# A change to a kernel

A Trainium2 kernel in raw Bass. Each change is traced through the code before it is run; then its result is given, and at the end why.

## The inputs

From the reference program:

~~~python
D_MODEL = 1024
BATCH = 1
SEQ = 256
DEPTH = 1
DEC_BATCH = 8
DEC_SEQ = 1
PAST_LEN = 2048
PAGE_SIZE = 128
CONV_DIM = D_MODEL
CONV_W = 3
HEAD_DIM = 64
N_HEADS = D_MODEL // HEAD_DIM
N_KV = max(N_HEADS // 8, 1)
GROUP = N_HEADS // N_KV
WINDOW = 128
ATTN_BLOCK = 128
ATTN_SCALE = HEAD_DIM ** -0.5
N_BUCKETS = 32
MAX_DISTANCE = 128
NEG_INF = -1e30
N_EXPERTS = 32
TOP_K = 4
D_EXPERT = D_MODEL
SWIGLU_ALPHA = 1.702
SWIGLU_LIMIT = 7.0
MOE_BLOCK = 128
EPS = 1e-5
IN_SPLITS = (CONV_DIM, CONV_DIM, CONV_DIM, N_HEADS * HEAD_DIM, N_KV * HEAD_DIM, N_KV * HEAD_DIM, D_MODEL, D_MODEL)
IN_DIM = sum(IN_SPLITS)
kernel_name = 'hybrid_shortconv_swa_moe_step'
_drawn_inputs = setup_inputs
def setup_inputs(seed: int = 0) -> dict:
    key = jax.random.key(seed)
    ks = jax.random.split(key, 24)
    def nrm(k, shape, s):
        return jax.random.normal(k, shape, jnp.float32) * s
    win_buf = min(WINDOW, PAST_LEN)
    return {
        'x_prompt': nrm(ks[0], (BATCH, SEQ, D_MODEL), 1.0),
        'x_sample': nrm(ks[1], (DEC_BATCH, DEC_SEQ, D_MODEL), 1.0),
        'state_conv': nrm(ks[2], (DEPTH, DEC_BATCH, CONV_W - 1, CONV_DIM), 1.0),
        'cache_k_win': nrm(ks[3], (DEPTH, DEC_BATCH, win_buf, N_KV, HEAD_DIM), 1.0),
        'cache_v_win': nrm(ks[4], (DEPTH, DEC_BATCH, win_buf, N_KV, HEAD_DIM), 1.0),
        'rel_bias': nrm(ks[5], (N_BUCKETS, N_HEADS), 0.5),
        'attn_norm_w': 1.0 + nrm(ks[6], (DEPTH, D_MODEL), 0.01),
        'w_in': nrm(ks[7], (DEPTH, D_MODEL, IN_DIM), D_MODEL ** -0.5),
        'conv_w': nrm(ks[8], (DEPTH, CONV_W, CONV_DIM), CONV_W ** -0.5),
        'q_norm_w': 1.0 + nrm(ks[9], (DEPTH, HEAD_DIM), 0.01),
        'k_norm_w': 1.0 + nrm(ks[10], (DEPTH, HEAD_DIM), 0.01),
        'sinks': nrm(ks[11], (DEPTH, N_HEADS), 0.5),
        'w_out': nrm(ks[12], (DEPTH, D_MODEL, D_MODEL), D_MODEL ** -0.5),
        'ffn_norm_w': 1.0 + nrm(ks[13], (DEPTH, D_MODEL), 0.01),
        'w_router': nrm(ks[14], (DEPTH, D_MODEL, N_EXPERTS), D_MODEL ** -0.5),
        'b_router': nrm(ks[15], (DEPTH, N_EXPERTS), 0.01),
        'w_up': nrm(ks[16], (DEPTH, N_EXPERTS, D_MODEL, 2 * D_EXPERT), D_MODEL ** -0.5),
        'b_up': nrm(ks[17], (DEPTH, N_EXPERTS, 2 * D_EXPERT), 0.01),
        'w_down': nrm(ks[18], (DEPTH, N_EXPERTS, D_EXPERT, D_MODEL), D_EXPERT ** -0.5),
        'b_down': nrm(ks[19], (DEPTH, N_EXPERTS, D_MODEL), 0.01),
    }
def setup_inputs(seed=0):
    import zlib
    import numpy as np
    out = dict(_drawn_inputs(seed))
    spreads = {}
    factors = {'q_norm_w': 8.0,
     'k_norm_w': 4.485,
     'sinks': 41.36,
     'b_up': 8.0,
     'b_down': 8.0,
     'b_router': 2.928}
    for name, (base, spread) in spreads.items():
        noise = np.random.default_rng([zlib.crc32(name.encode()), seed]).standard_normal(out[name].shape)
        drawn = base * np.exp(spread * noise) if base else spread * noise
        out[name] = __import__('jax').numpy.asarray(drawn.astype(out[name].dtype))
    for name, factor in factors.items():
        out[name] = (out[name] * factor).astype(out[name].dtype)
    return out
~~~

## The kernel

This version passes the check below. Parts that the changes do not touch are left out, as marked.

~~~python
from contextlib import ExitStack
import numpy as np
import concourse.bass as bass
from concourse import mybir
from concourse.alu_op_type import AluOpType as ALU
F32 = mybir.dt.float32
BF16 = mybir.dt.bfloat16
I32 = mybir.dt.int32
ACT = mybir.ActivationFunctionType
AX = mybir.AxisListType
D = 1024
SEQ, DEC = 256, 8
NT = SEQ + DEC
KT = D // 128
HD, NKV, GROUP = 64, 2, 8
NH = NKV * GROUP
WIN = 128
NBUCKET, MAXDIST = 32, 128
NE, TOPK = 32, 4
FF = 1024
EPS = 1e-5
NEG = -1e30
ALPHA, LIMIT = 1.702, 7.0
TOK = [(0, 128), (128, 128), (256, DEC)]
CAP = 64
# ... lines 26 to 28 left out
SLOT = 4096
# ... lines 30 to 51 left out
C_ID, C_BLK, C_TRI, C_ONE, C_IOTA, C_BUCKET, C_SEL, C_HEAD, C_N = 0, 128, 256, 384, 512, 577, 705, 739, 867
# ... lines 53 to 75 left out
    for c, (kind, half) in enumerate(groups):
# ... lines 77 to 82 left out
def plan():
    after = {n: [] for n in range(len(TILES))}
# ... lines 85 to 94 left out
    after[9].append(("cache_cols", 1))
    for u in range(len(UNITS)):
# ... lines 97 to 110 stand in the diff
    return steps
STEPS = plan()
COLS_FIRST = next(a for what, a in STEPS if what == "h_cols")
# ... lines 114 to 125 stand in the diff
PAIR_FILLS = 10
REGATHER = 4
OUTPUTS = [(0, 0), (1, 0), (0, 1), (1, 1)]
BY_ACT = ("cg", "gc", "ga")
# ... lines 130 to 136 stand in the diff
    def next(self):
        self.n = self.n + 1
        return self.n
def build(nc, x_prompt, x_sample, state_conv, cache_k, cache_v, rel_bias, attn_norm_w, w_in, conv_w, q_norm_w,
          k_norm_w, sinks, w_out, ffn_norm_w, w_router, b_router, w_up, b_up, w_down, b_down, consts,
          y_prompt, y_sample, conv_prompt, k_prompt, v_prompt, conv_sample, k_sample, v_sample):
    with ExitStack() as ctx:
        def sb(name, shape, dt=F32):
            return ctx.enter_context(nc.sbuf_tensor(name, shape, dt))
        def sem(name):
            return ctx.enter_context(nc.semaphore(name))
        ring = sb("ring", [128, SLOTS, SLOT])
        x = sb("x", [128, 3, D])
        hn = sb("hn", [128, 3, D])
        cst = sb("cst", [128, C_N])
        rows = sb("rows", [128, 128])
        cols = sb("cols", [128, V_N])
        rb = sb("rb", [NBUCKET, NH])
# ... lines 155 to 168 left out
        stat = sb("stat", [128, 64])
# ... lines 170 to 180 left out
        hT = one.take(KT * NT).rearrange("p (k n) -> p k n", k=KT)
# ... lines 182 to 186 left out
        qT = one.take(KT * NT).rearrange("p (k n) -> p k n", k=KT)
# ... lines 188 to 191 left out
        k_cache = ya.rearrange("p k n -> p (k n)")[:, 0:1024].rearrange("p (b f) -> p b f", b=DEC)
        v_cache = hn_flat[:, 1024:2048].rearrange("p (b f) -> p b f", b=DEC)
        k_cacheT = hn_flat[:, 2048:3072].rearrange("p (b s) -> p b s", b=DEC)
# ... lines 195 to 197 left out
        sprobT = sb("sprobT", [128, 128])
        xrow = conv_row
        xsT = hn[:, 2, :].rearrange("p (k s) -> p k s", k=KT)
# ... lines 201 to 218 left out
        sel = two.take(64).bitcast(BF16).rearrange("p (e s) -> p e s", e=2)
        NPOS = PASSES * NE + 2
        pick = late[:, 0:384].rearrange("p (m e s) -> p m e s", m=3, e=2)
# ... lines 222 to 224 left out
        s_parts = tmp[:].rearrange("p a n -> p (a n)")[:, 0:D // 2].bitcast(BF16)
# ... lines 226 to 228 left out
        s_pick = stab[:, 0:CAP].bitcast(BF16).rearrange("p (e s) -> p e s", e=2)
        lg = sb("lg", [128, 3, NE])
        mask = sb("mask", [128, 3, NE], BF16)
        count_w = sb("count_w", [128, 2, 128], BF16)
# ... lines 233 to 237 left out
        zeros = table.rearrange("p h s -> p (h s)")[:, 0:256].bitcast(BF16)
# ... lines 239 to 241 left out
        pA = ctx.enter_context(nc.psum_tensor("pA", [128, 2048], F32))
        pB = ctx.enter_context(nc.psum_tensor("pB", [128, 2, 512], F32))
        pM = ctx.enter_context(nc.psum_tensor("pM", [128, 2, 512], F32))
        rev_dram = nc.dram_tensor("rev_scratch", (NH, 3 * WIN), F32, kind="Internal")
# ... lines 246 to 251 stand in the diff
        ring_free = sem("ring_free")
        last_full = sem("last_full")
# ... lines 254 to 257 left out
        misc_full = sem("misc_full")
        misc_free = sem("misc_free")
# ... lines 260 to 264 left out
        norm_sq = sem("norm_sq")
        norm_in = sem("norm_in")
        norm_rt = sem("norm_rt")
# ... lines 268 to 273 stand in the diff
        sink_col_loaded = sem("sink_col_loaded")
        sq_ready = sem("sq_ready")
# ... lines 276 to 279 left out
        k_cache_loaded = sem("k_cache_loaded")
# ... lines 281 to 306 left out
        s_pick_ready = sem("s_pick_ready")
# ... lines 308 to 313 stand in the diff
        gpick_ready = sem("gpick_ready")
        sel_ready = sem("sel_ready")
# ... lines 316 to 323 left out
        y_ready_dve = sem("y_ready_dve")
# ... lines 325 to 330 stand in the diff
            if c == 0:
# ... lines 332 to 342 left out
        def _(sp):
            sp.dma_start(x[:, 0, :], x_prompt[0, 0:128, :]).then_inc(x_loaded[0], 16)
            sp.dma_start(x[0:DEC, 2, :], x_sample.rearrange("b t d -> (b t) d")).then_inc(x_loaded[2], 16)
# ... lines 346 to 352 stand in the diff
                if c < W_IN_CHUNKS:
# ... lines 354 to 359 left out
                for dst, src in parts:
                    sp.dma_start(dst, src).then_inc(ring_full[c % SLOTS], 16)
# ... lines 362 to 369 left out
            def pair(pairs2, odd, i, last=False):
                for j in range(PAIR_CHUNKS):
# ... lines 372 to 374 left out
                    if last and j == PAIR_CHUNKS - 1:
                        half = SLOT // 2
# ... lines 377 to 404 left out
            def store(fills):
# ... lines 406 to 410 left out
                sp.dma_start(y_sample.rearrange("b t d -> (b t) d"), xs_row).then_inc(final_stored, 16)
            store(PRE_FILLS + PAIR_FILLS * (PAIRS - 1) + 1)
            sp.wait_ge(flag_ready, 1)
            over = sp.value_load(flag[0:1, 0:1], min_val=0, max_val=1)
            sp.wait_ge(final_stored, 80)
            with sp.If(over > 0):
# ... lines 417 to 420 left out
                store(PRE_FILLS + PAIR_FILLS * PAIRS * PASSES - 5)
                sp.wait_ge(final_stored, 160)
        @block.gpsimd
# ... lines 424 to 432 stand in the diff
                           ffn_norm_w.rearrange("(j p r) -> p j r", p=128, r=UP_ROWS)).then_inc(fnorm_loaded, 16)
            pool.wait_ge(rev_stored, 16)
            def load_table(t0):
                for kv in range(NKV):
                    h0 = kv * GROUP + t0
                    src = bass.AP(rev_dram, h0 * 3 * WIN, [[1, 128], [3 * WIN, 4], [1, 2 * WIN]])
                    pool.dma_start(table[:, 4 * kv:4 * kv + 4, :], src).then_inc(table_loaded, 16)
            load_table(0)
            pool.wait_ge(misc_free, FILL["h_cols", 0])
            pool.dma_start(v_cache, cache_v.rearrange("b s h d -> s b (h d)")).then_inc(v_cache_loaded, 16)
            pool.dma_start(conv_sample[0, :, 0, :], state_conv[:, 1, :]).then_inc(stored, 16)
            pool.dma_start(k_sample[0, :, 0:WIN - 1].rearrange("b s h d -> b (s h d)"),
                           cache_k[:, 1:WIN].rearrange("b s h d -> b (s h d)")).then_inc(stored, 16)
# ... lines 446 to 452 left out
            pool.wait_ge(misc_free, FILL["k_rows", 0])
# ... lines 454 to 457 left out
            pool.wait_ge(misc_free, FILL["conv_rows", 1])
            pool.dma_start(conv_prompt[0, 0], conv_row[0:2, :]).then_inc(stored, 16)
            pool.dma_start(conv_sample[0, :, 1, :], conv_row[2:2 + DEC, :]).then_inc(stored, 16)
            pool.wait_ge(misc_free, FILL["values", 3])
# ... lines 462 to 464 left out
            pool.wait_ge(stored, 16 * 8)
# ... lines 466 to 475 stand in the diff
            nc.scalar.activation(hn[:, 0, :], x[:, 0, :], ACT.Square, accum_out=stat[:, 0:1]).then_inc(norm_sq, 1)
            act.wait_ge(norm_in, 1)
            nc.scalar.activation(stat[:, 4:6], stat[:, 4:6], ACT.Sqrt).then_inc(norm_rt, 1)
            act.wait_ge(norm_inv, 1)
            nc.scalar.activation(hn[:, 1, :], x[:, 1, :], ACT.Copy, scale=stat[:, 9:10]).then_inc(h1_ready, 1)
            act.wait_ge(x_loaded[2], 16)
            nc.scalar.activation(hn[0:DEC, 2, :], x[0:DEC, 2, :], ACT.Square,
# ... lines 483 to 488 stand in the diff
                              bass.AP(sinks.tensor, sinks.offset + kv * GROUP, [[0, 128], [1, GROUP]])).then_inc(sink_loaded, 16)
            sigs = 0
            for what, a in STEPS:
                if what == "square_in":
                    act.wait_ge(tile_free_dve, 1 if a == 0 else a + 2)
                    if a >= 2:
                        act.wait_ge(misc_free, FILL["square", a - 2])
                    src = kT if a == 0 else qT[:, a - 1, :]
                    nc.scalar.activation(tmp[:, a % 2, :], src, ACT.Square).then_inc(sq_ready, 1)
                elif what == "qknorm":
                    act.wait_ge(misc_free, FILL["square", a])
# ... lines 500 to 548 left out
            for what, a in BRANCH:
                if what == "out":
                    a, half = a
# ... lines 552 to 558 left out
                    if h == 1:
                        ins.then_inc(norm_sq, 1)
                elif what == "rms":
                    r = TOK[a][1]
                    norms += 1
                    act.wait_ge(norm_in, 2 + norms)
                    nc.scalar.activation(stat[0:r, 8 + a:9 + a], stat[0:r, 8 + a:9 + a], ACT.Sqrt).then_inc(norm_rt, 1)
                    act.wait_ge(rms_ready, norms)
                    nc.scalar.activation(hn[0:r, a, :], x[0:r, a, :], ACT.Copy,
                                         scale=stat[0:r, 12 + a:13 + a]).then_inc(hn_ready, 1)
            for n, a in enumerate((2, 0, 1)):
                r = TOK[a][1]
# ... lines 571 to 576 stand in the diff
                    nc.scalar.activation(sig[:, e, :], glu[:, e, :], ACT.Sigmoid, scale=ALPHA).then_inc(sig_ready, 1)
                    if e == 0:
                        act.wait_ge(aT_full, 2 * g + 1)
                        nc.scalar.activation(aT[:, 0].rearrange("p r s -> p (r s)"), pA[:, 0:512], ACT.Copy).then_inc(aT_ready, 1)
                act.wait_ge(aT_full, 2 * g + 2)
                nc.scalar.activation(aT[:, 1].rearrange("p r s -> p (r s)"), pA[:, 1024:1536], ACT.Copy).then_inc(aT_ready, 1)
# ... lines 583 to 586 left out
                nc.scalar.activation(y_pair[64:128, 0:512], pB[0:64, 1, :], ACT.Copy).then_inc(y_ready, 1)
# ... lines 588 to 596 left out
        def _(dve):
            V = nc.vector
            step = Count(dve_step)
            def link(ins):
                ins.then_inc(dve_step, 1)
                dve.wait_ge(dve_step, step.next())
            misc = Count(misc_full)
            def misc_bank():
                n = misc.next()
                dve.wait_ge(misc_full, n)
                return pM[:, (n - 1) % 2, :]
            V.memset(zeros, 0.0).then_inc(warm_ready, 1)
# ... lines 609 to 615 left out
            link(V.scalar_tensor_tensor(out=hn[:, 1, :], in0=x[:, 1, :], scalar=1.0, in1=x[:, 1, :],
                                        op0=ALU.mult, op1=ALU.mult, accum_out=stat[:, 1:2]))
            dve.wait_ge(norm_sq, 1)
            V.tensor_scalar(stat[:, 4:6], stat[:, 0:2], 1.0 / D, EPS, ALU.mult, ALU.add).then_inc(norm_in, 1)
            dve.wait_ge(norm_rt, 1)
# ... lines 621 to 631 stand in the diff
                src = misc_bank()[:, 0:nk * r].rearrange("p (k n) -> p k n", k=nk)
                dst = hT[:, k0:k0 + nk, t0:t0 + r]
                if scale is None:
# ... lines 635 to 638 left out
            for what, a in STEPS:
                if what == "vectors":
                    V.tensor_copy(cols[:], misc_bank()[:, 0:V_N]).then_inc(misc_free, 1)
# ... lines 642 to 644 left out
                    V.tensor_copy(rev_down, rev_sb[:, 2 * WIN - 2:WIN - 2:-1]).then_inc(misc_free, 1)
                elif what == "h_cols":
# ... lines 647 to 652 stand in the diff
                    if kind in ("k", "q", "v"):
                        dve.wait_ge(tile_full, a + 1)
                        dst = {"k": kT, "v": vT, "q": qT[:, t, :]}[kind]
                        V.tensor_copy(dst, src).then_inc(tile_free_dve, 1)
                        if kind == "v":
                            dve.wait_ge(tile_free_dve, DVE_TILES[a] + 1)
                            V.tensor_copy(vR, vT[:, 0:SEQ][:, ::-1]).then_inc(v_turned, 1)
                    elif kind == "xin":
                        dve.wait_ge(tile_full, a + 1)
                        dve.wait_ge(tile_free_act, ACT_TILES[a])
                        V.tensor_tensor(cx[:, t, 2:], src, cx[:, t, 2:], ALU.mult).then_inc(tile_free_dve, 1)
# ... lines 664 to 761 left out
                elif what == "values":
                    q, t0 = UNITS[a]
                    b = misc_bank()
                    dst = ya[:].rearrange("p (kv j) n -> p kv j n", kv=NKV)
# ... lines 766 to 772 stand in the diff
                    dve.wait_ge(v_last_stored, 16)
                    V.scalar_tensor_tensor(out=sprob[:], in0=b[:, 0:128], scalar=HD ** -0.5, in1=stab[:],
                                           op0=ALU.mult, op1=ALU.add).then_inc(misc_free, 1)
# ... lines 776 to 779 left out
                    V.tensor_tensor(stat[:, 50:51], stat[:, 48:49], ssink[:], ALU.add).then_inc(sexp_in, 1)
                elif what == "s_norm":
# ... lines 782 to 784 left out
                    V.tensor_scalar(sprob[:], sprob[:], stat[:, 51:52], None, ALU.mult).then_inc(sprob_ready, 1)
# ... lines 786 to 801 left out
            V.tensor_copy(count_w[:].rearrange("p a n -> p (a n)"), cst[:, C_TRI:C_TRI + 256])
            dve.wait_ge(wr_loaded, 32)
            for k in range(KT):
                ins = V.tensor_scalar(w_router_sb[:, k, :], w_router_sb[:, k, :],
                                      cols[:, V_FNORM + k:V_FNORM + k + 1], None, ALU.mult)
            ins.then_inc(wr_ready, 1)
            def s_picks(place):
                iota = cst[0:96, C_IOTA:C_IOTA + CAP].unsqueeze(1)
                return V.tensor_tensor(s_pick[0:96], iota.to_broadcast([96, 2, CAP]),
                                       place.unsqueeze(2).to_broadcast([96, 2, CAP]), ALU.is_equal)
            fulls = norms = 0
            for what, a in BRANCH:
                if what == "out":
                    a, half = a
                    r = TOK[a][1]
                    for h in ((0, 1) if a == 2 else (half,)):
                        xs = x[0:r, a, 512 * h:512 * h + 512]
                        if a < 2:
# ... lines 820 to 822 left out
                            V.tensor_tensor(xs, pA[:, o:o + 512], xs, ALU.add).then_inc(x_added, 1)
# ... lines 824 to 843 left out
                elif what == "s_split":
# ... lines 845 to 850 left out
                    link(V.tensor_copy(s_parts[0:DEC], h_s))
                    link(V.tensor_tensor(r_s, h_s, s_parts[0:DEC], ALU.subtract))
                    link(V.tensor_copy(p_s, r_s))
                    V.tensor_copy(s_parts[32:32 + DEC], p_s)
                    link(V.tensor_tensor(r_s, r_s, p_s, ALU.subtract))
                    V.tensor_copy(s_parts[64:64 + DEC], r_s).then_inc(s_parts_ready, 1)
                elif what == "count":
                    b = misc_bank()
                    if a == 0:
                        V.scalar_tensor_tensor(out=t32[0:DEC, 2, :], in0=b[0:DEC, NE:2 * NE], scalar=1.0,
                                               in1=mask[0:DEC, 2, :], op0=ALU.add, op1=ALU.mult)
                    V.scalar_tensor_tensor(out=t32[:, a, :], in0=b[:, 0:NE], scalar=1.0, in1=mask[:, a, :],
                                           op0=ALU.add, op1=ALU.mult).then_inc(misc_free, 1)
                    dve.wait_ge(misc_free, misc.n)
                    if a == 0:
                        place = t32[:, 0, 0:2].unsqueeze(2).to_broadcast([128, 2, CAP])
                        V.tensor_tensor(pick[:, 0], cst[:, C_IOTA + 1:C_IOTA + 1 + CAP].unsqueeze(1)
                                        .to_broadcast([128, 2, CAP]), place, ALU.is_equal).then_inc(first_pick, 1)
# ... lines 869 to 872 left out
                elif what == "logits":
# ... lines 874 to 891 left out
                    V.tensor_tensor(c, c, e, ALU.add).then_inc(mask_ready, 1)
                    V.tensor_scalar(stat[rows_, 52 + a:53 + a], top8[rows_, a, 0:1], -1.0, None,
                                    ALU.mult).then_inc(ex_in, 1)
            dve.wait_ge(first_pick, 1)
            iota = cst[:, C_IOTA + 1:C_IOTA + 1 + CAP].unsqueeze(1)
            V.tensor_tensor(pick[:, 1], iota.to_broadcast([128, 2, CAP]),
                            t32[:, 1, 0:2].unsqueeze(2).to_broadcast([128, 2, CAP]), ALU.is_equal).then_inc(first_pick, 1)
            fw = fnorm[:].unsqueeze(2).to_broadcast([128, KT, 128])
            def gathered(half, b):
                return V.tensor_copy(xrow[:, 512 * half:512 * half + 512], b)
# ... lines 902 to 913 stand in the diff
                                       place.unsqueeze(3).to_broadcast([128, 3, 2, CAP]), ALU.is_equal)
            def select(i):
                return V.tensor_copy(sel[0:96], cst[0:96, C_SEL:C_SEL + NE + 2][:, bass.ds(i * 2, 2)].unsqueeze(2)
                                     .to_broadcast([96, 2, CAP])).then_inc(sel_ready, 1)
            select(0)
            V.tensor_tensor(pick[:, 2], iota.to_broadcast([128, 2, CAP]),
                            t32[:, 2, 0:2].unsqueeze(2).to_broadcast([128, 2, CAP]), ALU.is_equal).then_inc(pick_ready, 1)
            V.memset(pos[:, :, PASSES * NE:], -1.0)
            V.tensor_scalar(pos[:, :, 0:NE], t32[:], -1.0, None, ALU.add)
            for n, a in enumerate((2, 0, 1)):
                rows_ = slice(0, TOK[a][1])
# ... lines 925 to 931 left out
            for q in range(1, PASSES):
                V.tensor_scalar(pos[:, :, q * NE:(q + 1) * NE], t32[:], -1.0 - CAP * q, None, ALU.add)
                for j in range(3):
# ... lines 935 to 941 stand in the diff
            assert misc0 == PRE_FILLS, misc0
# ... lines 943 to 947 left out
                def link(ins):
                    nonlocal n
                    n += 1
                    ins.then_inc(dve_step, 1)
                    dve.wait_ge(dve_step, base + n)
# ... lines 953 to 1012 left out
        def _(pe):
            fills = Count(misc_full)
            def misc_bank():
                if fills.n >= 2:
                    pe.wait_ge(misc_free, fills.n - 1)
                return pM[:, (fills.next() - 1) % 2, :]
            def matmul(out, w, m, start=True, stop=True):
                return pe.matmul(out, w, m, start=start, stop=stop, skip_group_check=True)
            def tr(out, src):
                return pe.transpose(out, src, ident[0:src.shape[0], 0:src.shape[0]])
            def columns(n, src, b):
# ... lines 1024 to 1026 left out
                mms[-1].then_inc(misc_full, 1)
                return mms[0]
            def keep_busy(w, m, n):
# ... lines 1030 to 1049 stand in the diff
                    if j == 0:
                        pe.wait_ge(ring_full[c % SLOTS], filled(c))
                    if a == 0:
                        pe.wait_ge(misc_free, FILL["h_cols", 0])
# ... lines 1054 to 1132 left out
                elif what == "values":
# ... lines 1134 to 1136 left out
                    for kv in range(NKV):
                        for b in range(q + 1):
                            for odd in range(2):
                                mm = matmul(o[HD * odd:HD * odd + HD, 256 * kv:256 * kv + 256],
                                            v_row[:, b + 1 - q, HD * kv:HD * kv + HD],
                                            probT[:, b, 4 * kv + odd:4 * kv + 4:2, :],
# ... lines 1143 to 1153 stand in the diff
                    tr(b[:, 0:128], sprobT[:]).then_inc(misc_full, 1)
                elif what == "s_turn":
                    b = misc_bank()
                    pe.wait_ge(sprob_ready, 1)
                    tr(b[:, 0:128], sprob[:]).then_inc(misc_full, 1)
                elif what == "s_values":
                    b = misc_bank()
                    pe.wait_ge(misc_free, fills.n - 1)
# ... lines 1162 to 1171 left out
                elif what == "conv_rows":
# ... lines 1173 to 1176 left out
                    mm.then_inc(misc_full, 1)
            pe.wait_ge(probT_ready, len(UNITS))
            pe.wait_ge(tile_free_act, ACT_TILES[len(TILES)])
            def out_part(a, n, k0, k1):
                w = ring[:, (W_IN_CHUNKS + n) % SLOTS, :].rearrange("p (k n) -> p k n", k=KT)
                t0, r = TOK[a]
                o = 1024 * a + 512 * n
# ... lines 1184 to 1192 stand in the diff
                    t0, r = TOK[a]
                    w = [ring[:, (W_IN_CHUNKS + h) % SLOTS, :].rearrange("p (k n) -> p k n", k=KT) for h in range(2)]
# ... lines 1195 to 1213 left out
                elif what == "x_cols":
# ... lines 1215 to 1217 left out
                    if a in (2, 4):
                        mm.then_inc(ring_free, 1)
# ... lines 1220 to 1244 stand in the diff
                        pe.wait_ge(mask_ready, 2)
                        matmul(b[0:DEC, NE:2 * NE], count_w[0:DEC, 0, 0:DEC], mask[0:DEC, 2, :])
                    else:
                        pe.wait_ge(mask_ready, 3)
                    matmul(b[:, 0:NE], count_w[0:DEC, 1, :], mask[0:DEC, 2, :], stop=False)
# ... lines 1250 to 1263 stand in the diff
                    matmul(b[:], pick[:, m].rearrange("p e s -> p (e s)"), hn[:, m, f], start=(m == 0), stop=False)
                matmul(b[:], s_pick[0:96].rearrange("p e s -> p (e s)"),
                       s_parts[0:96, f], start=False).then_inc(misc_full, 1)
            def x_turn(b, half):
                for k in range(4 * half, 4 * half + 4):
                    f = 256 * (k // 2)
# ... lines 1270 to 1281 stand in the diff
                    pe.wait_ge(misc_free, PAIR_FILLS * g + (misc0 + k - 1))
                    return pM[:, (misc0 + k) % 2, :]
# ... lines 1284 to 1294 left out
                def up(e):
                    def add_bias(n):
                        for a in range(2):
                            o = 1024 * a + 512 * n
                            mm = matmul(out(a, n), sel[0:96, e, :], bias_up[0:96, o:o + 512], start=False, stop=(n == 1))
                        return mm
# ... lines 1301 to 1311 stand in the diff
                            for a in range(2):
                                o = 2048 * (k % UP_ROWS) + 1024 * a + 512 * n
                                mm = matmul(out(a, n), xsT[:, k, 64 * e:64 * e + 64], w[:, o:o + 512],
# ... lines 1315 to 1317 left out
                        if k == UP_ROWS - 1:
                            pe.wait_ge(sel_ready, g + 1)
# ... lines 1320 to 1327 left out
                def down(e):
# ... lines 1329 to 1341 left out
                    for a in range(2):
                        mm = matmul(pB[64 * a:64 * a + 64, e, :], sel[0:96, e, :], bias_down[0:96, 512 * a:512 * a + 512],
# ... lines 1344 to 1349 stand in the diff
                if not last:
# ... lines 1351 to 1359 left out
                mm.then_inc(misc_full, 1)
# ... lines 1361 to 1421 left out
~~~

## The check

Each version is built for the chip and then run in the instruction-level simulator with its race detector on. The run must end, and the outputs must be finite and agree with the reference within bounds. A version can fail by a data race, a semaphore race, a deadlock, NaN or inf, wrong values, a read of memory that it has not written, or a refusal by the build. The simulator fills memory that was never written with NaN and refuses most reads of bytes that still belong to an earlier tile.

## Change 1, to the kernel above

~~~diff
--- before.py
+++ after.py
@@ -97,14 +97,14 @@
         n = 13 + 7 * u
         for d, what in ((0, "scores"), (1, "bias"), (2, "exp"), (3, "norm"), (5, "turn"), (6, "values")):
             after[n + d].append((what, u))
-    for n, what, part in ((14, "s_scores", 0), (15, "s_scores", 1), (16, "s_bias", 0), (18, "s_norm", 0),
+    for n, what, part in ((15, "s_scores", 0), (16, "s_bias", 0), (18, "s_norm", 0),
                           (21, "s_turn", 0), (24, "s_values", 0), (31, "s_values", 1)):
         after[n].append((what, part))
     after[34].append(("conv_rows", 0))
     after[36].append(("conv_rows", 1))
     for n in range(SPLITS):
         after[42 + n].append(("split", n))
-    steps = [("vectors", 0), ("bias_table", 0)] + [("h_cols", n) for n in (1, 2, 3, 4, 0)]
+    steps = [("vectors", 0)] + [("h_cols", n) for n in (1, 2, 3, 4, 0)] + [("bias_table", 0)]
     for n in range(len(TILES)):
         steps.append(("tile", n))
         steps += after[n]
@@ -114,12 +114,12 @@
 COLS = [(2, 0, 8), (0, 0, 4), (0, 4, 4), (1, 0, 4), (1, 4, 4)]
 BRANCH = [("out", (2, 0)), ("out", (0, 0)), ("x_cols", 0), ("rms", 2), ("out", (0, 1)), ("x_cols", 1), ("logits", 2),
           ("s_split", 0), ("out", (1, 0)), ("x_cols", 2), ("rms", 0), ("part", (0, 3)), ("x_cols", 3), ("logits", 0),
-          ("part", (3, 6)), ("count", 0), ("part", (6, KT)), ("out", (1, 1)), ("x_cols", 4), ("rms", 1),
-          ("logits", 1), ("gather", 1), ("count", 1)]
+          ("part", (3, 6)), ("count", 0), ("part", (6, KT)), ("out", (1, 1)), ("ahead", 1), ("x_cols", 4),
+          ("rms", 1), ("logits", 1), ("gather", 1), ("count", 1)]
 FILLS_OF = {"tile": 0, "square_in": 0, "split": 0, "qknorm": 0, "scores": 0, "bias": 0, "exp": 0, "norm": 0, "turn": 0, "s_norm": 0, "out": 0, "rms": 0,
-            "s_split": 0, "part": 0, "gather": 0}
+            "s_split": 0, "part": 0, "ahead": 0, "gather": 0, "s_scores": 2}
 FILL, _n = {}, 0
-for _s in STEPS + BRANCH + [("x_turn", 0), ("x_turn", 1)]:
+for _s in STEPS + BRANCH + [("x_turn", n) for n in range(4)]:
     _n += FILLS_OF.get(_s[0], 1)
     FILL[_s] = _n
 PRE_FILLS = _n
@@ -130,7 +130,7 @@
 ACT_TILES = [sum(t[0] in BY_ACT for t in TILES[:n]) for n in range(len(TILES) + 1)]
 DVE_TILES = [sum(t[0] not in BY_ACT for t in TILES[:n]) for n in range(len(TILES) + 1)]
 XIN_END = [18, 34]
-VECS = 6
+VECS = 5
 class Count:
     def __init__(self, sem, base=0):
         self.sem, self.n = sem, base
@@ -246,6 +246,7 @@
         x_loaded = [sem(f"x_loaded{m}") for m in range(3)]
         consts_loaded = sem("consts_loaded")
         vecs_loaded = sem("vecs_loaded")
+        rb_loaded = sem("rb_loaded")
         fnorm_loaded = sem("fnorm_loaded")
         sink_loaded = sem("sink_loaded")
         ring_full = [sem(f"ring_full{s}") for s in range(KEPT)]
@@ -268,6 +269,7 @@
         norm_inv = sem("norm_inv")
         h_ready = sem("h_ready")
         h1_ready = sem("h1_ready")
+        h2_ready = sem("h2_ready")
         x_added = sem("x_added")
         rms_ready = sem("rms_ready")
         hn_ready = sem("hn_ready")
@@ -308,6 +310,7 @@
         first_pick = sem("first_pick")
         first_full = sem("first_full")
         first_rows = sem("first_rows")
+        first_rows_act = sem("first_rows_act")
         total_full = sem("total_full")
         flag_ready = sem("flag_ready")
         s_parts_ready = sem("s_parts_ready")
@@ -325,6 +328,8 @@
         stored = sem("stored")
         final_stored = sem("final_stored")
         w_router_sb = sb("w_router_sb", [128, KT, NE])
+        def first_xs(n):
+            return pB[:, n, 0:256] if n < 2 else pA[:, 512 * n:512 * n + 256]
         block = ctx.enter_context(nc.Block())
         def w_in_chunk(c):
             w = w_in.rearrange("(k p) n -> p k n", p=128)
@@ -346,7 +351,7 @@
             for row, src in ((V_QN, q_norm_w), (V_KN, k_norm_w)):
                 sp.dma_start(rows[row:row + 1, :].rearrange("a (h d) -> a h d", h=2),
                              bass.AP(src.tensor, src.offset, [[0, 1], [0, 2], [1, HD]])).then_inc(vecs_loaded, 16)
-            sp.dma_start(rb[:], rel_bias).then_inc(vecs_loaded, 16)
+            sp.dma_start(rb[:], rel_bias).then_inc(rb_loaded, 16)
             for c in range(FIRST_CHUNKS):
                 if c >= SLOTS:
                     sp.wait_ge(ring_free, c - SLOTS + 1)
@@ -424,9 +429,9 @@
         def _(pool):
             pool.dma_start(conv_row[0:2 * DEC, :],
                            state_conv.rearrange("b j d -> (b j) d")).then_inc(state_loaded, 16)
-            pool.dma_start(k_cache, cache_k.rearrange("b s h d -> s b (h d)")).then_inc(k_cache_loaded, 16)
             pool.wait_ge(misc_free, FILL["bias_table", 0])
             pool.dma_start(rev_dram[:, :], rev_sb).then_inc(rev_stored, 16)
+            pool.dma_start(k_cache, cache_k.rearrange("b s h d -> s b (h d)")).then_inc(k_cache_loaded, 16)
             pool.dma_start(w_router_sb[:], w_router.rearrange("(k p) e -> p k e", p=128)).then_inc(wr_loaded, 16)
             pool.dma_start(brouter[:], bass.AP(b_router.tensor, b_router.offset, [[0, 128], [1, NE]])).then_inc(wr_loaded, 16)
             pool.dma_start(fnorm[:].rearrange("p (j r) -> p j r", r=UP_ROWS),
@@ -466,10 +471,10 @@
         @block.scalar
         def _(act):
             act.dma_start(x[:, 1, :], x_prompt[0, 128:256, :]).then_inc(x_loaded[1], 16)
-            act.dma_start(cst[:], consts).then_inc(consts_loaded, 16)
             act.dma_start(rows[V_ANORM:V_ANORM + KT, :], attn_norm_w.rearrange("(k p) -> k p", p=128)).then_inc(vecs_loaded, 16)
             act.dma_start(rows[V_FNORM:V_FNORM + KT, :], ffn_norm_w.rearrange("(k p) -> k p", p=128)).then_inc(vecs_loaded, 16)
             act.dma_start(rows[V_CONV:V_CONV + 3 * KT, :], conv_w.rearrange("j (k p) -> (j k) p", p=128)).then_inc(vecs_loaded, 16)
+            act.dma_start(cst[:], consts).then_inc(consts_loaded, 16)
             act.wait_ge(cleared, 1)
             nc.scalar.activation(stat[:, 63:64], stat[:, 62:63], ACT.Sqrt)
             act.wait_ge(x_loaded[0], 16)
@@ -483,6 +488,8 @@
                                  accum_out=stat[0:DEC, 2:3]).then_inc(norm_sq, 1)
             act.wait_ge(norm_in, 2)
             nc.scalar.activation(stat[0:DEC, 6:7], stat[0:DEC, 6:7], ACT.Sqrt).then_inc(norm_rt, 1)
+            act.wait_ge(norm_inv, 2)
+            nc.scalar.activation(hn[0:DEC, 2, :], x[0:DEC, 2, :], ACT.Copy, scale=stat[0:DEC, 10:11]).then_inc(h2_ready, 1)
             act.dma_start(sink_col[:], sinks.rearrange("(h a) -> h a", a=1)).then_inc(sink_col_loaded, 16)
             for kv in range(NKV):
                 act.dma_start(sink[:, kv, :],
@@ -571,6 +578,10 @@
                 act.wait_ge(ex_in, n + 1)
                 nc.scalar.activation(gate[0:r, a, :], lg[0:r, a, :], ACT.Exp,
                                      bias=stat[0:r, 52 + a:53 + a]).then_inc(ex_out, 1)
+            for n in (1, 3):
+                act.wait_ge(first_full, n + 1)
+                f = slice(256 * n, 256 * n + 256)
+                nc.scalar.activation(xrow[:, f], first_xs(n), ACT.Copy).then_inc(first_rows_act, 1)
             def pair(g, i):
                 for e in range(2):
                     act.wait_ge(glu_ready, 2 * g + (e + 1))
@@ -621,11 +632,6 @@
             V.reciprocal(stat[:, 8:10], stat[:, 4:6]).then_inc(norm_inv, 1)
             dve.wait_ge(norm_inv, 1)
             V.tensor_scalar(hn[:, 0, :], x[:, 0, :], stat[:, 8:9], None, ALU.mult).then_inc(h_ready, 1)
-            dve.wait_ge(norm_sq, 2)
-            V.tensor_scalar(stat[0:DEC, 6:7], stat[0:DEC, 2:3], 1.0 / D, EPS, ALU.mult, ALU.add).then_inc(norm_in, 1)
-            dve.wait_ge(norm_rt, 2)
-            link(V.reciprocal(stat[0:DEC, 10:11], stat[0:DEC, 6:7]))
-            V.tensor_scalar(hn[0:DEC, 2, :], x[0:DEC, 2, :], stat[0:DEC, 10:11], None, ALU.mult).then_inc(h_ready, 1)
             def columns(n, scale):
                 m, k0, nk = COLS[n]
                 t0, r = TOK[m]
@@ -647,6 +653,13 @@
                     if a == COLS_FIRST:
                         dve.wait_ge(misc_free, 1)
                     columns(a, V_ANORM).then_inc(misc_free, 1)
+                    if a == 2:
+                        dve.wait_ge(norm_sq, 2)
+                        V.tensor_scalar(stat[0:DEC, 6:7], stat[0:DEC, 2:3], 1.0 / D, EPS, ALU.mult,
+                                        ALU.add).then_inc(norm_in, 1)
+                    elif a == 3:
+                        dve.wait_ge(norm_rt, 2)
+                        V.reciprocal(stat[0:DEC, 10:11], stat[0:DEC, 6:7]).then_inc(norm_inv, 1)
                 elif what == "tile":
                     kind, _, _, t = TILES[a]
                     src = pB[:, a % 2, 0:NT]
@@ -766,7 +779,8 @@
                     V.tensor_copy(dst[:, :, t0 // 2:t0 // 2 + 2, 128 * q:128 * q + 128],
                                   b.rearrange("p (kv j n) -> p kv j n", kv=NKV, j=2)).then_inc(misc_free, 1)
                 elif what == "s_scores":
-                    V.tensor_copy(sprobT[:, 64 * a:64 * a + 64], misc_bank()[:, 0:64]).then_inc(misc_free, 1)
+                    for kv in range(NKV):
+                        V.tensor_copy(sprobT[:, 64 * kv:64 * kv + 64], misc_bank()[:, 0:64]).then_inc(misc_free, 1)
                 elif what == "s_bias":
                     b = misc_bank()
                     dve.wait_ge(misc_free, FILL["sample_table", 0])
@@ -902,12 +916,15 @@
             def x_turned(half, b):
                 return V.tensor_tensor(xsT[:, 4 * half:4 * half + 4, :], b.rearrange("p (k s) -> p k s", k=4),
                                        fw[:, 4 * half:4 * half + 4, :], ALU.mult)
-            for half in range(2):
-                dve.wait_ge(first_full, half + 1)
-                gathered(half, pA[:, 512 * half:512 * half + 512]).then_inc(first_rows, 1)
-            dve.wait_ge(fnorm_loaded, 16)
-            for half in range(2):
-                x_turned(half, misc_bank()).then_inc(misc_free, 1)
+            for n in (0, 2):
+                dve.wait_ge(first_full, n + 1)
+                f = slice(256 * n, 256 * n + 256)
+                V.tensor_copy(xrow[:, f], first_xs(n)).then_inc(first_rows, 1)
+                if n == 0:
+                    dve.wait_ge(fnorm_loaded, 16)
+                for k in (n, n + 1):
+                    V.tensor_tensor(xsT[:, 2 * k:2 * k + 2, :], misc_bank()[:, 0:256].rearrange("p (k s) -> p k s", k=2),
+                                    fw[:, 2 * k:2 * k + 2, :], ALU.mult).then_inc(misc_free, 1)
             def picks(place, first):
                 iota = cst[:, C_IOTA + first:C_IOTA + first + CAP].unsqueeze(1).unsqueeze(1)
                 return V.tensor_tensor(pick, iota.to_broadcast([128, 3, 2, CAP]),
@@ -935,7 +952,7 @@
                     V.tensor_scalar(s_pos[32 * j:32 * j + DEC, q * NE:(q + 1) * NE], t32[0:DEC, 2, :], -1.0 - CAP * q, None,
                                     ALU.add)
             dve.wait_ge(total_full, 1)
-            link(V.tensor_reduce(stat[:, 60:61], pB[:, 1, 0:NE], AX.X, ALU.max))
+            link(V.tensor_reduce(stat[:, 60:61], pB[:, 0, 0:NE], AX.X, ALU.max))
             link(V.tensor_scalar(flag_f32[:], stat[0:1, 60:61], float(CAP), None, ALU.is_gt))
             V.tensor_copy(flag[0:1, 0:1], flag_f32[:]).then_inc(flag_ready, 1)
             misc0 = misc.n
@@ -1030,20 +1047,18 @@
                 for _ in range(n):
                     matmul(pB[:, 0, 0:m.shape[1]], w, m)
             pe.wait_ge(warm_ready, 1)
-            keep_busy(zeros[:, 0:128], zeros, 17)
+            keep_busy(zeros[:, 0:128], zeros, 24)
             pe.wait_ge(consts_loaded, 16)
             pe.wait_ge(vecs_loaded, 16 * VECS)
             for what, a in STEPS:
                 if what == "vectors":
                     tr(misc_bank()[:, 0:V_N], rows[0:V_N, :]).then_inc(misc_full, 1)
                 elif what == "bias_table":
+                    pe.wait_ge(rb_loaded, 16)
                     matmul(misc_bank()[0:NH, 0:128], rb[:], cst[0:NBUCKET, C_BUCKET:C_BUCKET + 128]).then_inc(misc_full, 1)
                 elif what == "h_cols":
                     b = misc_bank()
-                    if COLS[a][0] == 1:
-                        pe.wait_ge(h1_ready, 1)
-                    else:
-                        pe.wait_ge(h_ready, 1 if COLS[a][0] == 0 else 2)
+                    pe.wait_ge((h_ready, h1_ready, h2_ready)[COLS[a][0]], 1)
                     columns(a, hn, b)
                 elif what == "tile":
                     kind, c, j, t = TILES[a]
@@ -1143,11 +1158,13 @@
                                             start=(b == 0), stop=(b == q))
                     mm.then_inc(misc_full, 1)
                 elif what == "s_scores":
-                    b = misc_bank()
-                    s = slice(HD * a, HD * a + HD)
+                    banks = [misc_bank() for kv in range(NKV)]
                     for n in range(DEC):
-                        mm = matmul(b[:, 8 * n:8 * n + 8], k_cacheT[s, n, :], qT[s, :, SEQ + n])
-                    mm.then_inc(misc_full, 1)
+                        for kv in range(NKV):
+                            s = slice(HD * kv, HD * kv + HD)
+                            mm = matmul(banks[kv][:, 8 * n:8 * n + 8], k_cacheT[s, n, :], qT[s, :, SEQ + n])
+                            if n == DEC - 1:
+                                mm.then_inc(misc_full, 1)
                 elif what == "s_bias":
                     b = misc_bank()
                     pe.wait_ge(misc_free, fills.n - 1)
@@ -1184,9 +1201,8 @@
                 for k in range(k0, k1):
                     mm = matmul(pA[:, o:o + 512], yc[:, k, t0:t0 + r], w[:, k], start=(k == 0), stop=(k == KT - 1))
                 return mm
-            def first_gather(m, h):
-                return matmul(pA[:, 512 * h:512 * h + 512], pick[:, m].rearrange("p e s -> p (e s)"),
-                              hn[:, m, 512 * h:512 * h + 512], start=(m == 0), stop=(m == 1))
+            def first_gather(n):
+                return matmul(first_xs(n), pick[:, 0].rearrange("p e s -> p (e s)"), hn[:, 0, 256 * n:256 * n + 256], stop=False)
             for what, a in BRANCH:
                 if what == "out":
                     a, n = a
@@ -1220,25 +1236,31 @@
                     if a == 4:
                         pe.wait_ge(first_pick, 1)
                         pe.wait_ge(hn_ready, 2)
-                        first_gather(0, 0)
+                        first_gather(0)
+                        first_gather(1)
+                elif what == "ahead":
+                    b = pM[:, (fills.n + 1) % 2, :]
+                    pe.wait_ge(misc_free, fills.n)
+                    pe.wait_ge(misc_free, FILL["x_cols", 3])
+                    for k in range(4):
+                        matmul(b[:, 0:NE], hT[:, k, 128:256], w_router_sb[:, k, :], start=(k == 0), stop=False)
                 elif what == "logits":
                     b = misc_bank()
                     t0, r = TOK[a]
-                    pe.wait_ge(misc_free, FILL["x_cols", {2: 0, 0: 2, 1: 3}[a]])
+                    pe.wait_ge(misc_free, FILL["x_cols", {2: 0, 0: 2, 1: 4}[a]])
                     pe.wait_ge(wr_ready, 1)
-                    for k in range(KT):
-                        if a == 1 and k == 4:
-                            pe.wait_ge(misc_free, FILL["x_cols", 4])
+                    for k in range(4 if a == 1 else 0, KT):
                         mm = matmul(b[0:r, 0:NE], hT[:, k, t0:t0 + r], w_router_sb[:, k, :],
                                     start=(k == 0), stop=(k == KT - 1))
                     mm.then_inc(misc_full, 1)
                 elif what == "gather":
-                    first_gather(0, 1)
+                    first_gather(2)
+                    first_gather(3)
                     pe.wait_ge(s_parts_ready, 1)
                     pe.wait_ge(s_pick_ready, 1)
-                    for h in range(2):
-                        matmul(pA[:, 512 * h:512 * h + 512], s_pick[0:96].rearrange("p e s -> p (e s)"),
-                               s_parts[0:96, 512 * h:512 * h + 512], start=False, stop=False)
+                    for n in range(4):
+                        matmul(first_xs(n), s_pick[0:96].rearrange("p e s -> p (e s)"),
+                               s_parts[0:96, 256 * n:256 * n + 256], start=False, stop=False)
                 elif what == "count":
                     b = misc_bank()
                     if a == 0:
@@ -1250,14 +1272,28 @@
                     if a == 1:
                         matmul(b[:, 0:NE], count_w[:, 1, :], mask[:, 0, :], start=False, stop=False)
                     matmul(b[:, 0:NE], count_w[:, 0, :], mask[:, a, :], start=False).then_inc(misc_full, 1)
-            for m in (2, 0, 1):
-                rs = TOK[m][1]
-                mm = matmul(pB[:, 1, 0:NE], count_w[0:rs, 1, :], mask[0:rs, m, :], start=(m == 2), stop=(m == 1))
-            mm.then_inc(total_full, 1)
+            def totals():
+                for m in (2, 0, 1):
+                    rs = TOK[m][1]
+                    mm = matmul(pB[:, 0, 0:NE], count_w[0:rs, 1, :], mask[0:rs, m, :], start=(m == 2), stop=(m == 1))
+                mm.then_inc(total_full, 1)
             pe.wait_ge(first_pick, 2)
             pe.wait_ge(hn_ready, 3)
-            for h in range(2):
-                first_gather(1, h).then_inc(first_full, 1)
+            def first_turn(n):
+                b = misc_bank()
+                if n % 2:
+                    pe.wait_ge(first_rows_act, n // 2 + 1)
+                else:
+                    pe.wait_ge(first_rows, n // 2 + 1)
+                for k in range(2):
+                    mm = tr(b[:, 128 * k:128 * k + 128], xrow[:, 256 * n + k:256 * n + 256:2])
+                mm.then_inc(misc_full, 1)
+            for n in range(4):
+                matmul(first_xs(n), pick[:, 1].rearrange("p e s -> p (e s)"), hn[:, 1, 256 * n:256 * n + 256],
+                       start=False).then_inc(first_full, 1)
+                if n:
+                    if n < 3:
+                        first_turn(n - 1)
             def gather(b, half):
                 f = slice(512 * half, 512 * half + 512)
                 for m in range(2):
@@ -1270,12 +1306,7 @@
                     o = 128 * (k % 4)
                     mm = tr(b[:, o:o + 128], xrow[:, f + k % 2:f + 256:2])
                 mm.then_inc(misc_full, 1)
-            for half in range(2):
-                b = misc_bank()
-                pe.wait_ge(first_rows, half + 1)
-                x_turn(b, half)
-            misc0 = fills.n
-            assert misc0 == PRE_FILLS, misc0
+            misc0 = PRE_FILLS
             pe.wait_ge(bias_cast, SPLITS)
             def pair(g, pairs2, odd, first=False, last=False):
                 def bank(k):
@@ -1301,11 +1332,13 @@
                     def out(a, n):
                         return pA[64 * a:64 * a + 64, 1024 * e + 512 * n:1024 * e + 512 * n + 512]
                     for k in range(KT):
-                        if e == 0 and k % 4 == 0:
-                            if first:
-                                pe.wait_ge(misc_free, FILL["x_turn", k // 4])
-                            else:
-                                pe.wait_ge(misc_free, PAIR_FILLS * g + (misc0 - PAIR_FILLS + 4 + k // 4))
+                        if first and e == 0 and k % 2 == 0:
+                            if k == 2:
+                                first_turn(2)
+                                first_turn(3)
+                            pe.wait_ge(misc_free, FILL["x_turn", k // 2])
+                        if not first and e == 0 and k % 4 == 0:
+                            pe.wait_ge(misc_free, PAIR_FILLS * g + (misc0 - PAIR_FILLS + 4 + k // 4))
                         if k % UP_ROWS == 0:
                             w, in_ring = chunk(4 * e + k // UP_ROWS)
                         for n in range(2):
@@ -1344,6 +1377,9 @@
                                     start=False)
                     mm.then_inc(down_done, 1)
                 up(0)
+                if first:
+                    assert fills.n == PRE_FILLS, fills.n
+                    totals()
                 up(1)
                 act_turn(0)
                 k = 0
~~~

### Trace

1. The hunks in order.
- `plan()`: the two `s_scores` steps become one at tile 15; `bias_table` moves behind the five `h_cols`.
- `BRANCH`/`FILLS_OF`: new step `ahead` (0 fills); `s_scores` counts 2; `x_turn` goes from 2 to 4 fills.
- `VECS` 6 to 5, with new `rb_loaded`; new `h2_ready` and `first_rows_act`.
- `first_xs(n)`: pB bank 0, pB bank 1, pA bank 2, pA bank 3, 256 columns each.
- Pool: the `k_cache` load moves behind the `rev_dram` store. ACT queue: `cst` loads after the three vector loads.
- Sample norm: the scaled copy moves to ACT; the DVE parts move into `h_cols` 2 and 3.
- ACT copies quarters 1 and 3 into `xrow`; DVE copies 0 and 2 and turns quarters.
- Totals move from pB bank 1 to pB bank 0, issued after `up(0)`.
- PE: 24 warm-up matmuls, the `ahead` logits, interleaved `s_scores`, quarter gathers and `first_turn`.

2. Fill counts. `s_scores` gave 1+1 and now gives 2; `x_turn` adds 2. PRE_FILLS grows by 2, so the parity of `pM[:, (misc0 + k) % 2, :]` holds. PE makes four `first_turn` calls: 0 and 1 in the loop (at n=1, n=2), 2 and 3 inside `up(0)` at k=2. `assert fills.n == PRE_FILLS` follows `up(0)`, after all four. DVE takes two `misc_bank()` per n in (0, 2), also four, before its own assert. The counts agree.

3. Loads. `vecs_loaded` receives two SP loads and three ACT loads: 5 × 16 = 80 = `16 * VECS`. `rb` has its own `pe.wait_ge(rb_loaded, 16)` before the `bias_table` matmul. PE still waits for `consts_loaded` before its first transpose.

4. Start-up order. Fills are now vectors 1, `h_cols` 1,2,3,4,0 as 2 to 6, `bias_table` 7. DVE's `dve.wait_ge(misc_free, 1)` at `h_cols` 1 means that `cols` is written, and only the vectors copy can supply that 1. Pool waits for 7, then stores, loads `k_cache`, and later waits for 6 before `v_cache` overwrites `hn[:, 1]`. `k_cache` lies in `ya`, and `k_cache_loaded` still marks its arrival. Where `rev_sb` lies is in lines left out; no printed line makes its later write collide.

5. Can the sample norm deadlock? ACT: Square raises `norm_sq` to 2, waits `norm_in` 2, Sqrt gives `norm_rt` 2, waits `norm_inv` 2, copies, raises `h2_ready`. DVE: at `h_cols` 2 it waits `norm_sq` 2 and raises `norm_in`; at `h_cols` 3 it waits `norm_rt` 2 and raises `norm_inv`. PE needs `h2_ready` only for `h_cols` 0, the last. `h1_ready`, for columns 3 and 4, is raised earlier on ACT. There is no cycle. `stat[0:DEC, 10:11]` is read by ACT after `norm_inv` 2, so the removed `link` is replaced. ACT's Square and Copy both write `hn[0:DEC, 2, :]`, ordered through `norm_sq` and `norm_inv`. `k_cacheT` occupies the same bytes later, after the DVE has drained `h_cols` 0. `norm_in` totals are unchanged, so `2 + norms` holds.

6. `s_scores`. With F fills before it, the first bank waits for `misc_free` F-1, the second for F; both banks are free before the first matmul. Freeing fill F asks nothing of fill F+1. Row halves 0:64 and 64:128 are different row tiles; the Trainium skill's PSUM page forbids those only in one bank, and here they go to two pM banks. Each kv signals at n=7, and matmuls complete in program order. DVE drains kv 0 then kv 1 into `sprobT` columns 0:64 and 64:128. `s_bias`, at tile 16, follows with its wait on all earlier fills.

7. `ahead`. Let N be `fills.n` there. `x_cols` 4 takes fill N+1 in bank N%2; `logits` 1 takes N+2 in bank (N+1)%2, the bank `ahead` selects. Its old content is fill N (`count` 0), released by `misc_free` N, which `ahead` waits for. DVE frees it before `out (1, 1)`, so no cycle arises. The operand `hT[:, 0:4, 128:256]` is COLS[3], covered by `FILL["x_cols", 3]`. `w_router_sb` is covered by the earlier `wr_ready` wait. `logits` 1 continues k=4..7 with `start=False` after waiting for `x_cols` 4; no start touches that bank between. The ACT chain shown tests only `out` and `rms`, so it does nothing for `ahead`.

8. Quarter gathers: are the target banks free? Quarters 0 and 1 start in `x_cols` 4, in pB, whose tile readers are done: ACT by the printed `tile_free_act` wait, DVE because its later `x_added` work follows in order. Where `out (2, 0)` accumulates is not printed; its sum is consumed before `x_cols` 0 can transpose that x. Quarters 2 and 3 start in `gather`, in pA banks 2 and 3. These held `out (1, 0)` and `out (1, 1)`; x tile 1 was added before `x_cols` 3 and 4 could transpose it, though that wait itself is left out. Each quarter has its own bank, started once and closed by the tile-1 matmul; the `s_parts` matmuls between use `start=False`. The bits are safe.

9. Quarter evacuation. PE: full 1, full 2, turn 0 (needs `first_rows` 1), full 3, turn 1 (needs `first_rows_act` 1), full 4, then `up(0)`. DVE: copy 0, turns 0 and 1, then copy 2 at full 3, which PE raised before turn 1. ACT: copy 1 at full 2, copy 3 at full 4. In `up(0)`, k=0 waits for turn 0; at k=2, turns 2 and 3 need `first_rows` 2 and `first_rows_act` 2, both obtainable. k=2,4,6 wait for turns 1,2,3, matching `xsT[:, 2 * k:2 * k + 2]`. Meanwhile `up(0)` writes pA banks 0 and 1, while DVE and ACT read banks 2 and 3. `up(1)` writes those only after turns 2 and 3 saw both copies.

10. Does ACT's write to `xrow` race with the earlier `conv_row` stores? DVE wrote the same bytes with no wait for the stores between `first_pick` and its copy, so any DVE wait for the stores lies before `first_pick`. ACT follows `first_full`, which PE raises after `first_pick` 2; the ordering carries over. Each turn reads only its own quarter.

11. Totals. pB bank 0 held quarter 0; PE passed `first_rows` 1 in turn 0, so the write is safe. DVE now blocks on `total_full` until `up(0)` ends. Does `up(0)` need DVE work behind that wait? The printed waits are the turns and `sel_ready` 1, given by `select(0)`, both earlier. Next writer of pB bank 0 is `down(0)`, after `act_turn(0)`, whose data comes from the DVE pair loop behind the linked reduce. The read is over first. That no hidden line rewrites `mask` in between rests on left-out lines 925 to 931.

12. Weighing. No printed line yields a certain fault. The riskiest new access is the totals matmul into pB bank 0 where quarter 0 lay, together with DVE's later wait; `pe.wait_ge(first_rows, n // 2 + 1)` in `first_turn(0)` and the early `select(0)` close both. Remaining doubt lies in omitted aliases of `rev_sb` and omitted waits on `h_ready`. The forecast is a pass.

Verdict before the run: it passes the check (chance of passing: 80 in 100).

### Result

The version deadlocked.

~~~text
DeadlockException: Deadlock detected!
simulate(): machine quiescent with 17 timeline(s) still parked — deadlock:
  core 0 I-120: parked on SemWait { wait: SyncWait { sync_type: semaphore, id: 116, ant_name: Some("ring_free"), wait_mode: sem_ge_imm, wait_value: Some(17), wait_reg: None }, receive_overhead_ns: 0 }
  core 0 I-1605: parked on SemWait { wait: SyncWait { sync_type: semaphore, id: 123, ant_name: Some("misc_full"), wait_mode: sem_ge_imm, wait_value: Some(47), wait_reg: None }, receive_overhead_ns: 7 }
  core 0 I-2997: parked on SemWait { wait: SyncWait { sync_type: semaphore, id: 183, ant_name: Some("sel_ready"), wait_mode: sem_ge_imm, wait_value: Some(1), wait_reg: None }, receive_overhead_ns: 29 }
[cut]
~~~

## Trying a fix

The message shows `misc_full` short of 47 and `sel_ready` short of 1; it is cut, and names no engine. Each `up` chunk holds rows of 2048 in a SLOT of 4096, and `chunk(4 * e + k // UP_ROWS)` covers KT = 8 rows with four chunks, so UP_ROWS is 2. PE therefore waits for `sel_ready` 1 at k = 1 of `up(0)`, but issues `first_turn(2)` only at k = 2. DVE calls `select(0)` only after all four turns, so it waits for the third: likely fill 47, PRE_FILLS - 1. Each waits for the other. `ring_free` 17 likely only follows. Moving turns 2 and 3 into `up(0)` set this off. `select(0)` must precede the wait for turn 2. Placed after turn 1, it stays close to its old order and keeps the late turns in `up(0)`.

~~~diff
--- before.py
+++ after.py
@@ -917,4 +917,7 @@
                 return V.tensor_tensor(xsT[:, 4 * half:4 * half + 4, :], b.rearrange("p (k s) -> p k s", k=4),
                                        fw[:, 4 * half:4 * half + 4, :], ALU.mult)
+            def select(i):
+                return V.tensor_copy(sel[0:96], cst[0:96, C_SEL:C_SEL + NE + 2][:, bass.ds(i * 2, 2)].unsqueeze(2)
+                                     .to_broadcast([96, 2, CAP])).then_inc(sel_ready, 1)
             for n in (0, 2):
                 dve.wait_ge(first_full, n + 1)
@@ -926,12 +929,10 @@
                     V.tensor_tensor(xsT[:, 2 * k:2 * k + 2, :], misc_bank()[:, 0:256].rearrange("p (k s) -> p k s", k=2),
                                     fw[:, 2 * k:2 * k + 2, :], ALU.mult).then_inc(misc_free, 1)
+                if n == 0:
+                    select(0)
             def picks(place, first):
                 iota = cst[:, C_IOTA + first:C_IOTA + first + CAP].unsqueeze(1).unsqueeze(1)
                 return V.tensor_tensor(pick, iota.to_broadcast([128, 3, 2, CAP]),
                                        place.unsqueeze(3).to_broadcast([128, 3, 2, CAP]), ALU.is_equal)
-            def select(i):
-                return V.tensor_copy(sel[0:96], cst[0:96, C_SEL:C_SEL + NE + 2][:, bass.ds(i * 2, 2)].unsqueeze(2)
-                                     .to_broadcast([96, 2, CAP])).then_inc(sel_ready, 1)
-            select(0)
             V.tensor_tensor(pick[:, 2], iota.to_broadcast([128, 2, CAP]),
                             t32[:, 2, 0:2].unsqueeze(2).to_broadcast([128, 2, CAP]), ALU.is_equal).then_inc(pick_ready, 1)
~~~

After turns 0 and 1 DVE raises `sel_ready` to 1 without needing `up(0)`, so PE passes k = 1 and issues turns 2 and 3. The count of `sel_ready` is unchanged. `sel` is written somewhat earlier, and its arena may share bytes with something in left-out lines, though PE still reads the gathers' operands in later passes. The totals and the quarter copies have not run to the end yet and may hide a second fault. A pass is likely. Chance of passing: 80 in 100.

The patched version passed the check.

The run confirms that the early `select(0)` ends the hang; the patched version was not run on a chip. This cures the fault and keeps every part of the change. The first try's "must precede the wait for turn 2" is too strong: PE could issue `first_turn(2)` and `first_turn(3)` before its `sel_ready` wait. Its statement that the quarter copies had not run to the end is false: none of the four needs anything behind the blocked waits. The totals had indeed not run. The space shared with `sel` was a guess at left-out lines.

## Why change 1 failed

The deciding rule comes from the code: a wait must not need an increment that its own engine's later instruction makes possible. Before the change, PE issued both `x_turn` fills before `up(0)`, so DVE reached `select(0)` without needing anything from inside `up(0)`. A chip would hang too: the Trainium skill's hang page gives unsatisfiable semaphore waits as a cause.

The trace in hindsight. The decisive omission runs through steps 9 and 11. Step 11 says: "The printed waits are the turns and `sel_ready` 1, given by `select(0)`, both earlier." That is true of the `total_full` wait, but it was the only wait they were compared with. `select(0)` is earlier than that, but later than DVE's waits for turns 2 and 3.

Step 9 went from k = 0 to k = 2 and called `first_rows` 2 and `first_rows_act` 2 "both obtainable". They are, but PE never reaches k = 2. Running k = 0, 1, 2 beside the DVE loop would have closed the cycle.

Step 2's equal counts of four turns are right, but they show nothing about order. Step 12 repeats the omission by resting on "the early `select(0)`", and its claim that no printed line yields a certain fault is false. The patched version passed, so no second fault showed in the check.

To carry over. When producer instructions move later in their engine's order, into a loop or elsewhere, list every wait of that engine that they now stand behind. For each, check that the awaited increment does not need the moved work, directly or through another engine.
